# A change to a kernel

A Trainium2 kernel in raw Bass. Each change is traced through the code before it is run; then its result is given, and at the end why.

## The inputs

From the reference program:

~~~python
D_MODEL = 2048
BATCH = 1
SEQ = 512
DEPTH = 2
DEC_BATCH = 8
DEC_SEQ = 1
PAST_LEN = 512
PAGE_SIZE = 128
N_META = 16
NORM_EPS = 1e-6
POOL_WIDTH = D_MODEL // 2
POOL_WINDOWS = (2, 4, 8, 16)
POOL_GROUP = POOL_WIDTH // len(POOL_WINDOWS)
POOL_CTX = max(POOL_WINDOWS) - 1
ATTN_WIDTH = D_MODEL // 2
DA_HEADS = 8
DA_VDIM = ATTN_WIDTH // DA_HEADS
DA_QKDIM = DA_VDIM // 2
DA_SCALE = DA_QKDIM ** -0.5
ROT_DIM = DA_QKDIM // 4
ROPE_THETA = 500000.0
LAMBDA_INIT = 0.8 - 0.6 * math.exp(-0.3 * 0)
Q_BLOCK = 128
EVEN_SPLITS = [POOL_WIDTH, 2 * POOL_WIDTH, 2 * POOL_WIDTH + ATTN_WIDTH,
               2 * POOL_WIDTH + 2 * ATTN_WIDTH, 2 * POOL_WIDTH + 3 * ATTN_WIDTH]
EVEN_IN = 2 * POOL_WIDTH + 4 * ATTN_WIDTH
GLA_HEADS = 4
GLA_KW = D_MODEL // 2
GLA_VW = D_MODEL
GLA_KDIM = GLA_KW // GLA_HEADS
GLA_VDIM = GLA_VW // GLA_HEADS
GLA_RANK = 16
GLA_TAU = 16.0
GLA_CHUNK = 64
ODD_SPLITS = [GLA_KW, 2 * GLA_KW, 2 * GLA_KW + GLA_VW, 2 * GLA_KW + 2 * GLA_VW]
~~~

The reference program's inputs, by name, type and shape:

~~~text
x_prompt: float32 [1, 512, 2048]
x_sample: float32 [8, 1, 2048]
cache_k: float32 [40, 128, 8, 128]
cache_v: float32 [40, 128, 8, 128]
state_pool: float32 [8, 15, 1024]
state_gla: float32 [8, 4, 256, 512]
page_table: int32 [8, 4]
meta_tokens: float32 [16, 2048]
pre_norm_0: float32 [2048]
post_norm_0: float32 [2048]
w_in_0: float32 [2048, 6144]
pool_w_0: float32 [4, 256, 256]
pool_scale_0: float32 [1024]
lambda_q1_0: float32 [64]
lambda_k1_0: float32 [64]
lambda_q2_0: float32 [64]
lambda_k2_0: float32 [64]
subln_0: float32 [128]
w_out_0: float32 [2048, 2048]
pre_norm_1: float32 [2048]
post_norm_1: float32 [2048]
w_in_1: float32 [2048, 6160]
gla_wa2_1: float32 [16, 1024]
gla_ba_1: float32 [1024]
gla_norm_1: float32 [512]
w_out_1: float32 [2048, 2048]
~~~

## The kernel

This version passes the check below. Parts that the changes do not touch are left out, as marked.

~~~python
from contextlib import ExitStack
import numpy as np
import concourse.bass as bass
from concourse import mybir
F32 = mybir.dt.float32
F32R = mybir.dt.float32r
I32 = mybir.dt.int32
ALU = mybir.AluOpType
ACT = mybir.ActivationFunctionType
AX = mybir.AxisListType
P = 128
D = 2048
KT = D // P
HC = KT // 2
META, SEQ, NB = 16, 512, 8
TP = META + SEQ
T = TP + NB
TH = T // 2
# ... lines 19 to 26 left out
CTX = 15
GH, GK, GV, RANK, TAU = 4, 256, 512, 16, 16.0
# ... lines 29 to 38 left out
    def __init__(self, sem, phases, by=1):
        self.sem, self.by, self.start, self.names, start = sem, by, {}, {}, 0
# ... lines 41 to 46 left out
    def before(self, phase, name, i=0):
# ... lines 48 to 122 left out
def build(nc, A, O, n_both, n_first, n_second):
    y_prompt, y_sample, k_prompt, v_prompt, pool_prompt, gla_prompt, k_sample, v_sample, pool_sample, gla_sample = O
    ctx = ExitStack()
    with ctx:
        def sb(name, shape, dt=F32, where=ctx):
            return where.enter_context(nc.sbuf_tensor(name, shape, dt))
        def sem(name):
            return ctx.enter_context(nc.semaphore(name))
        h_dram = nc.dram_tensor("h_residual", [2, KT, P, T], F32, kind="Internal").ap()
        q_dram = nc.dram_tensor("q_sample_rows", [PAIRS, NB, 2 * P], F32, kind="Internal").ap()
        sn_dram = nc.dram_tensor("new_key_scores", [PAIRS, NB, 4], F32, kind="Internal").ap()
# ... lines 134 to 142 left out
        rstd = sb("rstd", [P, 2, TH])
        tz = sb("tz", [P, 2, TH])
        te = sb("te", [P, 2, TH])
# ... lines 146 to 149 left out
        rstdf = rstd[:].rearrange("p a t -> p (a t)")
        proj = [ctx.enter_context(nc.psum_tensor(f"proj{i}", [P, 2, 512], F32)) for i in range(2)]
        score = ctx.enter_context(nc.psum_tensor("score", [P, 1024], F32))
        scratch = [ctx.enter_context(nc.psum_tensor(f"scratch{i}", [P, 512], F32)) for i in range(2)]
        banks = [proj[0][:, 0, :], proj[0][:, 1, :], proj[1][:, 0, :], proj[1][:, 1, :],
                 score[:, 0:512], score[:, 512:1024], scratch[0][:], scratch[1][:]]
        s_const, s_rows = sem("s_const"), sem("s_rows")
        s_tok, s_diag = sem("s_tok"), sem("s_diag")
        s_xin = [sem(f"s_xin{i}") for i in range(5)]
        s_xt = sem("s_xt")
        s_xd, s_xa = sem("s_xd"), sem("s_xa")
        s_raw = [sem("s_raw0"), sem("s_raw1")]
        s_hi, s_lo = sem("s_hi"), sem("s_lo")
        s_tile = sem("s_tile")
        s_evac = sem("s_evac")
        s_xhi, s_x = sem("s_xhi"), sem("s_x")
        s_sq, s_acc = sem("s_sq"), sem("s_acc")
        s_ss, s_rstd = sem("s_ss"), sem("s_rstd")
        s_hst, s_hld = sem("s_hst"), sem("s_hld")
        s_yt, s_hn = sem("s_yt"), sem("s_hn")
        s_yout = [sem("s_yout"), sem("s_yout_first")]
        s_fH, s_hc, s_fT, s_res, s_zero = sem("s_fH"), sem("s_hc"), sem("s_fT"), sem("s_res"), sem("s_zero")
        s_lam, s_v = sem("s_lam"), sem("s_v")
        s_a, s_vc = sem("s_a"), sem("s_vc")
        s_full = sem("s_full")
        s_fd, s_fa = sem("s_fd"), sem("s_fa")
        s_store = sem("s_store")
        full = Signal(s_full, [("pair", PAIR_JOBS, PAIRS), ("head", HEAD_JOBS, GH)])
        free_d = Signal(s_fd, [("credit", "ab", 1), ("pair", BY_DVE["pair"], PAIRS), ("head", BY_DVE["head"], GH)])
        free_a = Signal(s_fa, [("credit", "ab", 1), ("pair", BY_ACT["pair"], PAIRS), ("head", BY_ACT["head"], GH)])
        def freed(phase, job, i):
            return (free_a if job in BY_ACT[phase] else free_d).at(phase, job, i)
        def freed_back(phase, job, i):
            sig = free_a if job in BY_ACT[phase] else free_d
            names = sig.names[phase]
            return sig.sem, i * len(names) + (sig.start[phase] + names.index(job) + 1 - len(names))
        def bank_of(phase, job):
            return scratch[JOBS[phase].index(job) % 2]
        class Chain:
            def __init__(self, sem, eng):
                self.sem, self.eng, self.base, self.n, self.i, self.per = sem, eng, 0, 0, None, 0
            def enter(self, i, per):
                self.base += self.n
                self.n, self.i, self.per = 0, i, per
            def leave(self, times):
                assert self.n == self.per, (self.n, self.per)
                self.base += self.per * times
                self.n, self.i = 0, None
            def link(self, ins):
                self.mark(ins)
                self.eng.wait_ge(self.sem, self.value())
            def mark(self, ins):
                ins.then_inc(self.sem, 1)
                self.n += 1
            def value(self):
                return self.base + self.n + (0 if self.i is None else self.i * self.per)
        sig = lambda name, *phases, by=1: Signal(sem(name), phases, by)
        score_ready = sig("scores_ready", ("pair", SCORES, PAIRS))
        max_ready = sig("max_ready", ("pair", ATTN, PAIRS))
        exp_done = sig("exp_done", ("credit", "a", 1), ("pair", ATTN, PAIRS))
        pd_ready = sig("pd_ready", ("pair", ATTN, PAIRS))
        rope_ready = sig("rope_ready", ("pair", ["qA", "kA", "qB", "kB"], PAIRS))
        osq_ready = sig("osq_ready", ("pair", ["A", "B", "s"], PAIRS))
        ro_ready = sig("ro_ready", ("pair", ["A", "B", "s"], PAIRS), ("head", ["o"], GH))
        sigmoid_ready = sig("sigmoid_ready", ("pair", ["gA", "gB", "p0", "p1"], PAIRS), ("head", ["g0", "g1", "g2", "g3"], GH))
        s_qk, s_kout = sem("s_qk"), sem("s_kout")
        s_vout = [sem("s_vout0"), sem("s_vout1")]
        s_sg, s_pw, s_uout = sem("s_sg"), sem("s_pw"), sem("s_uout")
        s_qb = [sem(f"s_qb{i}") for i in range(KB)]
        s_kv = [sem(f"s_kv{i}") for i in range(KB)]
        s_prod, s_kred = sem("s_prod"), sem("s_kred")
        s_snr, s_sns, s_sn = sem("s_snr"), sem("s_sns"), sem("s_sn")
        s_d, s_mix = sem("s_d"), sem("s_mix")
        s_init = sem("s_init")
        s_qblk = sem("s_qblk")
        s_c1 = sem("s_c1")
        s_lr = sem("s_lr")
        s_zg, s_ga, s_g = sem("s_zg"), sem("s_ga"), sem("s_g")
        s_refs, s_last = sem("s_refs"), sem("s_last")
        chunks = [str(c) for c in range(5)]
        dq_ready = sig("dq_ready", ("head", chunks, GH))
        dec_ready = sig("decays_ready", ("head", chunks, GH))
# ... lines 232 to 238 stand in the diff
        s_so = sem("s_so")
        s_sout = [sem("s_sout0"), sem("s_sout1")]
        s_gout, s_gsq, s_gadd, s_gadd2 = sem("s_gout"), sem("s_gsq"), sem("s_gadd"), sem("s_gadd2")
        s_srow = sem("s_srow")
        s_head = sem("s_head")
        stage = ExitStack()
        xin = [sb(f"xin{i}", [P, D], where=stage) for i in range(5)]
        rows = sb("rows", [85, P], where=stage)
        stage.close()
        stage = ExitStack()
        sb0 = lambda name, shape, dt=F32: sb(name, shape, dt, stage)
        first = sb0("first", [P, n_first])
        causal, rot = first[:, 0:P], first[:, P:2 * P]
        cos, sin = first[:, 256:256 + T], first[:, 256 + T:256 + 2 * T]
        o = 256 + 2 * T
        tsel, tmask, tmap = first[:, o:o + 16], first[:, o + 16:o + 32], first[:, o + 32:o + 34]
        ssel, smap = first[:, o + 34:o + 50], first[:, o + 50:o + 52]
        counts = first[:, o + 52:o + 116].rearrange("p (g t) -> p g t", g=4)
        qT = [sb0(f"qT{i}", [P, T]) for i in range(2)]
        kT = [sb0(f"kT{i}", [P, T]) for i in range(2)]
        qblk = sb0("qblk", [P, 2 * TAIL])
        ktok = sb0("ktok", [P, TT, P])
        qk_tok = sb0("qk_tok", [32, 2, 2, P])
        vtok = [sb0(f"vtok{i}", [P, TT + 1, P]) for i in range(2)]
        vs = sb0("vs", [P, 2, NB])
        probw = sb0("probw", [P, 2 * (16 + TP)])
        pd = sb0("pd", [P, T])
        pdT = [sb0(f"pdT{i}", [P, 512]) for i in range(2)]
        oT = sb0("oT", [P, T])
        kv = [sb0(f"kv{i}", [P, NPG, 2 * P]) for i in range(KB)]
        qb = [sb0(f"qb{i}", [P, 2 * P]) for i in range(KB)]
        sall = sb0("sall", [P, NPG, 4 * NB])
        sprob = sb0("sprob", [4 * NB, 512])
        pds = sb0("pds", [P, 96])
        vrow = sb0("vrow", [P, 4 * P])
        enew = sb0("enew", [4 * NB, 2 * NB])
        small = sb0("small", [P, 48])
        small2 = sb0("small2", [P, 48])
        ub = sb0("ub", [P, 2, 16 + T])
        pw = sb0("pw", [P, 2, 256])
        spool = sb0("spool", [NB * CTX, 256])
        utok = sb0("utok", [32, 256])
        lam4 = sb0("lam4", [P, 4, 64])
        lam = sb0("lam", [P, 8])
        pages = sb0("pages", [1, NB * NPG], I32)
        maskr = sb0("maskr", [P, 2, P], F32R)
        prob = probw[:, 0:2 * TP].rearrange("p (m t) -> p m t", m=2)
        win = [probw[:, 0:16 + TP], probw[:, 16 + TP:2 * (16 + TP)]]
        stage.close()
        stage = ExitStack()
        sb1 = lambda name, shape, dt=F32: sb(name, shape, dt, stage)
        hbuf = sb1("hbuf", [P, KT, T])
        acc = sb1("acc", [P, T])
        ybuf = sb1("ybuf", [P, 11, 4, P])
        stage.close()
        stage = ExitStack()
        lower = sb1("lower", [P, n_second])
# ... lines 296 to 303 stand in the diff
        gv = sb1("gv", [P, TT + 1, GV])
        eq = sb1("eq", [P, 2, P])
        ek = sb1("ek", [P, 2, KLEN])
        ed = sb1("ed", [P, 2, P])
        el = sb1("el", [P, 2, P])
        kd = sb1("kd", [P, GK])
        kdt = sb1("kdt", [P, GK])
        st = sb1("st", [P, P])
        state = sb1("state", [P, 2, GV])
        og = sb1("og", [P, 4, T])
        refs = sb1("refs", [P, 2, 17])
        lastr = sb1("lastr", [P, 2, 5])
        elast = sb1("elast", [P, 2, 5])
        eg = sb1("eg", [P, 2, NB])
        sst = [sb1(f"sst{i}", [P, 2, GV]) for i in range(2)]
        vb = [sb1(f"vb{i}", [P, GV]) for i in range(2)]
        stage.close()
        w_in0, w_out0, w_in1, w_out1 = A["w_in_0"], A["w_out_0"], A["w_in_1"], A["w_out_1"]
        eps, one = stat[:, 0:1], stat[:, 1:2]
        score2 = score[:].rearrange("p (b n) -> p b n", b=2)
        sq_of = [tzf, tef]
        def tile_at(buf, i, a=0, b=T):
            return buf[:, bass.ds(i, 1), a:b].rearrange("p o t -> p (o t)")
        def wchunk(w, col, kc, width=P):
            return w[kc * HC * P:(kc + 1) * HC * P, bass.ds(col, width)].rearrange("(k p) n -> p k n", p=P)
        def pair_col(i, g):
            base = {"q": C_Q, "k": C_K, "v": C_V, "g": C_AG, "u": C_U, "p": C_PG}[PAIR_TILES[i][0]]
            return (g + 1) * 256 + (base + P * (PAIR_TILES[i][1] in "B1") - 256)
        def head_col(i, s):
            kind, j = HEAD_TILES[i][0], int(HEAD_TILES[i][1])
            base, step = {"q": (G_Q, GK), "k": (G_K, GK), "v": (G_V, GV), "g": (G_G, GV)}[kind]
            return (s + 1) * step + (base + P * j - step)
        def y_buffer(i):
            i %= 15
            return wraw[:, i // 2, 4 * (i % 2):4 * (i % 2) + 4, :] if i < 4 else ybuf[:, i - 4]
        def pieces(i):
            two = [(scratch[0][:], scratch[1][:]), (proj[1][:, 0, :], proj[1][:, 1, :]),
                   (proj[0][:, 0, :], proj[0][:, 1, :]), (score[:, 0:512], score[:, 512:1024])]
            return two[i % 4]
        block = ctx.enter_context(nc.Block())
        @block.sync
        def _(sp):
            def load(n, kc, w, col, width=P):
                src = wchunk(w, col, kc, width)
                sp.wait_ge(s_lo, 2 * n + kc + 1)
                sp.dma_start(wraw[:, kc, :, 0:width], src).then_inc(s_raw[kc], 16)
            xp, xs, mt = A["x_prompt"][0], A["x_sample"].rearrange("b s d -> (b s) d"), A["meta_tokens"]
            sp.dma_start(both[:], A["both"]).then_inc(s_const, 16)
            sp.dma_start(xin[0][0:META, :], mt).then_inc(s_xin[0], 16)
            sp.dma_start(xin[0][META:P, :], xp[0:P - META, :]).then_inc(s_xin[0], 16)
            sp.dma_start(xin[4][0:TAIL, :], xp[SEQ - TAIL:SEQ, :]).then_inc(s_xin[4], 16)
            sp.dma_start(xin[4][TAIL:TB, :], xs).then_inc(s_xin[4], 16)
            for tt in range(1, TT):
                sp.dma_start(xin[tt][:], xp[tt * P - META:(tt + 1) * P - META, :]).then_inc(s_xin[tt], 16)
            load(0, 0, w_in0, pair_col(0, 0))
            load(0, 1, w_in0, pair_col(0, 0))
            sp.dma_start(pool_sample[:, 0:CTX - 1, :], A["state_pool"][:, 1:CTX, :]).then_inc(s_store, 16)
            sp.wait_ge(s_xd, 14)
            sp.wait_ge(s_xa, 6)
            sp.wait_ge(s_tok, 5)
            sp.wait_ge(s_cols, 1)
            sp.dma_start(first[:], A["first"]).then_inc(s_c0, 16)
            sp.dma_start(pages[:], A["page_table"].rearrange("b (o n) -> o (b n)", o=1)).then_inc(s_c0, 16)
            for i, name in enumerate(("lambda_q1_0", "lambda_k1_0", "lambda_q2_0", "lambda_k2_0")):
                sp.dma_start(lam4[:, i, :], A[name].rearrange("(o n) -> o n", o=1).to_broadcast([P, 64])).then_inc(s_c0, 16)
            ck = A["cache_k"].rearrange("n p h e -> n p (h e)")
            cv = A["cache_v"].rearrange("n p h e -> n p (h e)")
            def pair(g, skip=0):
                def pages_of(cache, b):
                    page = [sp.value_load(pages[0:1, b * NPG + pg:b * NPG + pg + 1], min_val=0, max_val=PHYS - 1) for pg in range(NPG)]
                    return [cache[bass.ds(p, 1), :, bass.ds(g * 256, 256)].rearrange("o p d -> p (o d)") for p in page]
                def fetch(cache, b, ready, src=None):
                    src = src or pages_of(cache, b)
                    sp.wait_ge(*ready)
                    for pg in range(NPG):
                        sp.dma_start(kv[b % KB][:, pg, :], src[pg]).then_inc(s_kv[b % KB], 16)
                def fetch_q(b):
                    sp.dma_start(qb[b % KB][:], q_dram[bass.ds(g, 1), b, :].to_broadcast([P, 2 * P])).then_inc(s_qb[b % KB], 16)
                for c in range(skip, 24):
                    load(12 * g + c // 2, c % 2, w_in0, pair_col(c // 2, g))
                    if c == 14:
                        sp.wait_ge(s_qk, 96 * g + 97)
                    for b in QUERY_FETCH.get(c, ()):
                        if b >= KB:
                            sp.wait_ge(s_prod, 8 * g + b - KB + 1)
                        fetch_q(b)
                    for b in KEY_FETCH.get(c, ()):
                        if c == 12 and b == 0:
                            sp.wait_ge(s_c0, 96)
                        fetch(ck, b, (s_kred, 8 * g + b - KB + 1) if b >= KB else free_d.before("pair", BY_DVE["pair"][0], g))
                    values = VALUE_FETCH.get(c, ())
                    if c == 23:
                        late = [pages_of(cv, b) for b in values]
                    for b in values:
                        if b < KB:
                            fetch(cv, b, (s_kred, 8 * g + b + KB + 1))
                        else:
                            fetch(cv, b, full.at("pair", "V0", g), late[b - KB])
                    if skip and c == 5:
                        sp.dma_start(h_dram[0].rearrange("k p t -> p k t"), mix[:]).then_inc(s_hst, 16)
                    if c == 13:
                        dst = sn_dram[bass.ds(g, 1)].rearrange("o b c -> (o b) c")
                        sp.wait_ge(s_snr, g + 2)
                        sp.dma_start(dst, small2[TAIL:TB, 0:4]).then_inc(s_sns, 16)
                    if c == 14:
                        src = sn_dram[bass.ds(g, 1)].rearrange("o b (c e) -> (o b c) e", e=1)
                        sp.wait_ge(s_sns, g * 16 + 16)
                        sp.dma_start(small2[0:4 * NB, 40:41], src).then_inc(s_sn, 16)
            pair(0, skip=2)
            with sp.Fori(1, PAIRS) as g:
                pair(g)
            def out_proj(n0, w, i):
                for par in range(2):
                    for kc in range(2):
                        load(n0 + par + 2 * i, kc, w, 256 * (i + 1) + (P * par - 256))
            with sp.Fori(0, KT // 2) as i:
                out_proj(N_OUT0, w_out0, i)
            for kc in range(2):
                load(N_LR, kc, w_in1, G_LR, RANK)
            def head(s):
                for c in range(24):
# ... lines 425 to 433 stand in the diff
                out_proj(N_OUT1, w_out1, i)
            yp, ys = y_prompt[0], y_sample.rearrange("b s d -> (b s) d")
            for i in range(20):
                kq, tt, buf = i // 5, i % 5, y_buffer(i)
                f = slice(kq * 512, (kq + 1) * 512)
                sp.wait_ge(s_res, i + 1)
                cut = lambda a, b: buf[a:b].rearrange("p k e -> p (k e)")
                if tt == 0:
                    sp.dma_start(yp[0:P - META, f], cut(META, P)).then_inc(s_yout[i < 5], 16)
                elif tt < TT:
                    sp.dma_start(yp[tt * P - META:(tt + 1) * P - META, f], cut(0, P)).then_inc(s_yout[i < 5], 16)
                else:
                    sp.dma_start(yp[SEQ - TAIL:SEQ, f], cut(0, TAIL)).then_inc(s_yout[i < 5], 16)
                    sp.dma_start(ys[:, f], cut(TAIL, TB)).then_inc(s_yout[i < 5], 16)
            sp.wait_ge(s_yout[0], 16 * 18)
            sp.wait_ge(s_yout[1], 16 * 6)
            sp.wait_ge(s_store, 16)
            sp.wait_ge(s_hst, 16 + 16 * KT)
        @block.gpsimd
        def _(pool):
            def lo(c, slot, width=P):
                kc = slot % 2
                pool.wait_ge(s_hi, c + 1)
                pool.tensor_tensor(wlo[:, slot, :, 0:width], wraw[:, kc, :, 0:width],
                                   whi[:, slot, :, 0:width].bitcast(F32), ALU.subtract).then_inc(s_lo, 1)
            def accumulate(r, j, k):
                pool.wait_ge(s_sq, (r - 1) * KT + k + 1)
                if isinstance(k, int) and k == 0:
                    pool.tensor_copy(acc[:], sq_of[j]).then_inc(s_acc, 1)
                else:
                    pool.wait_ge(s_acc, (r - 1) * KT + k)
                    pool.tensor_tensor(acc[:], acc[:], sq_of[j], ALU.add).then_inc(s_acc, 1)
            pool.sem_inc(s_lo, 2)
            lo(0, 0)
            lo(1, 1)
            def pair(g):
                for s in range(24):
                    lo(24 * g + s + 2, (s + 2) % 4)
            with pool.Fori(0, PAIRS) as g:
                pair(g)
            def out_proj(r, n0, i, par, last=False, narrow=False):
                n, slot = n0 + 2 * i + par, (2 * (n0 + par) + 2) % 4
                if not last:
                    for kc in range(2):
                        lo(2 * n + 2 + kc, slot + kc, RANK if narrow else P)
                if not (last or narrow):
                    accumulate(r, par, 2 * i + par)
            for par in range(2):
                out_proj(1, N_OUT0, 0, par)
            with pool.Fori(1, KT // 2 - 1) as i:
                for par in range(2):
                    out_proj(1, N_OUT0, i, par)
            out_proj(1, N_OUT0, KT // 2 - 1, 0)
            out_proj(1, N_OUT0, KT // 2 - 1, 1, narrow=True)
            for kc in range(2):
                lo(2 * N_HEAD + kc, (2 * N_HEAD + kc) % 4)
            with pool.Fori(0, GH) as s:
                for c in range(24):
                    lo(24 * s + 2 * N_HEAD + c + 2, (2 * N_HEAD + c + 2) % 4)
                    if c == 22:
                        pool.wait_ge(s_gsq, 2 * s + 1)
                        for x, y in ((gq[:, 0, 0:TP], gq[:, 1, 0:TP]), (gk[:, 0, 0:TP], gk[:, 1, 0:TP])):
                            pool.tensor_tensor(x, x, y, ALU.add).then_inc(s_gadd, 1)
                        pool.wait_ge(s_gadd, 3 * s + 2)
                        pool.tensor_tensor(gq[:, 0, 0:TP], gq[:, 0, 0:TP], gk[:, 0, 0:TP], ALU.add).then_inc(s_gadd, 1)
            for par in range(2):
                out_proj(3, N_OUT1, 0, par)
            with pool.Fori(1, KT // 2 - 1) as i:
                for par in range(2):
                    out_proj(3, N_OUT1, i, par)
            out_proj(3, N_OUT1, KT // 2 - 1, 0)
            out_proj(3, N_OUT1, KT // 2 - 1, 1, last=True)
        @block.scalar
        def _(act):
            chain = Chain(s_a, act)
            def split(n, kc, par, width=P):
                act.wait_ge(s_raw[kc], n * 16 + 16)
                act.wait_ge(s_tile, n + 1)
                act.activation(whi[:, 2 * par + kc, :, 0:width], wraw[:, kc, :, 0:width], ACT.Copy).then_inc(s_hi, 1)
            def square(r, j, k, src, ready=None):
                if not (isinstance(k, int) and r == 1 and k < 2):
                    act.wait_ge(s_acc, (r - 1) * KT + k - 1)
                act.activation(sq_of[j] if src.shape[1] == T else (tz, te)[j][:], src, ACT.Square).then_inc(s_sq, 1)
            def finish_rms(r):
                act.wait_ge(s_ss, r + 1)
                chain.link(act.activation(rstd[:], score2[:, :, 0:TH], ACT.Ln, scale=1.0 / D, bias=eps))
                act.activation(rstd[:], rstd[:], ACT.Exp, scale=-0.5).then_inc(s_rstd, 1)
# ... lines 521 to 545 left out
            act.wait_ge(s_cols, 1)
# ... lines 547 to 682 left out
            def out_proj(r, n0, i, par, last=False, narrow=False):
                n = n0 + 2 * i + par
                if not last:
                    for kc in range(2):
                        split(n + 1, kc, (n0 + par + 1) % 2, RANK if narrow else P)
                act.wait_ge(s_tile, n + 3)
                square(r, par, 2 * i + par, proj[(n0 + par) % 2][:, :, 0:TH])
# ... lines 690 to 850 left out
        def _(pe):
# ... lines 852 to 855 left out
            def chunk(n, par, kc):
# ... lines 857 to 860 left out
                for a in range(2):
                    for k in range(HC):
                        x = slice(a * TH, (a + 1) * TH)
                        kt = kc * HC + k
                        out = proj[par][:, a, 0:TH]
# ... lines 866 to 870 left out
            def first_tile(n, par, stage):
                pe.wait_ge(s_evac, n + 1)
                for i, kt in enumerate(X_ORDER[stage]):
# ... lines 874 to 878 left out
                    for a in range(2):
                        x = slice(a * TH, (a + 1) * TH)
                        out = proj[par][:, a, 0:TH]
# ... lines 882 to 885 left out
            def sum_squares(r):
                pe.wait_ge(s_acc, KT * r - 1)
                for a in range(2):
                    matmul(score2[:, a, 0:TH], ones, acc[:, a * TH:(a + 1) * TH], stop=False)
                pe.wait_ge(s_sq, KT * r)
                for a in range(2):
                    last = matmul(score2[:, a, 0:TH], ones, te[:, a, :], start=False)
# ... lines 893 to 896 left out
            for i in range(20):
# ... lines 898 to 901 left out
                if i == 7:
                    pe.wait_ge(s_rows, 16 * 8)
                    transpose(banks[7][:, 0:85], rows[:, :]).then_inc(s_v, 1)
                    pe.wait_ge(s_cols, 1)
# ... lines 906 to 910 left out
            def token_rstd():
                pe.wait_ge(s_diag, 1)
                for a in range(2):
                    last = matmul(score2[:, a, 0:TH], ones, tz[:, a, :])
                last.then_inc(s_ss, 1)
            def pair(g):
                n0 = 12 * g
                def job(name):
# ... lines 919 to 924 left out
                    return scratch[k % 2]
                def done(last):
                    last.then_inc(s_full, 1)
                def run(op):
# ... lines 929 to 951 left out
                    if kind in ("RQ", "RK"):
                        a = int(op[2])
                        pe.wait_ge(s_c0, 96)
                        pe.wait_ge(s_evac, n0 + 2 * hb + (kind == "RK") + 3)
                        done(matmul(out[:, 0:TH], rot, tz[:, a, :]))
# ... lines 957 to 1019 left out
                    elif kind == "PO":
# ... lines 1021 to 1023 left out
                        for k in range(2):
                            last = matmul(out[:, 0:TH], pw[:, k, j * P:(j + 1) * P], ub[:, k, META + a * TH:META + (a + 1) * TH],
# ... lines 1026 to 1072 left out
            for k in range(KT):
                pe.wait_ge(s_sq, KT + k + 1)
                for a in range(2):
                    last = matmul(score2[:, a, 0:TH], ones, (tz, te)[k % 2][:, a, :], start=k == 0, stop=k == KT - 1)
# ... lines 1077 to 1079 left out
                for a in range(2):
                    x, out = slice(a * TH, (a + 1) * TH), scratch[a][0:RANK, 0:TH]
                    matmul(out, wlo[:, w[0], w[1], 0:RANK], xhi[:, k, x], start=k == 0, stop=False)
                    matmul(out, whi[:, w[0], w[1], 0:RANK], xlo[:, k, x], start=False, stop=False)
                    lr = matmul(out, whi[:, w[0], w[1], 0:RANK], xhi[:, k, x], start=False, stop=k == KT - 1)
# ... lines 1085 to 1088 left out
                for a in range(2):
                    x, out = slice(a * TH, (a + 1) * TH), proj[1][:, a, 0:TH]
# ... lines 1091 to 1096 left out
            def head(s):
                n0 = N_HEAD + 12 * s
                def job(name):
# ... lines 1100 to 1105 left out
                    return scratch[k % 2]
                def done(last):
                    last.then_inc(s_full, 1)
                def run(op):
# ... lines 1110 to 1121 left out
                    if op[0] == "G":
                        j, a = int(op[1]), int(op[2])
                        pe.wait_ge(s_lr, 2)
                        pe.wait_ge(s_wa2, s * 16 + 16)
                        done(matmul(out[:, 0:TH], wa2[:, j * P:(j + 1) * P], lrT[:, a * TH:(a + 1) * TH]))
# ... lines 1127 to 1187 left out
            def token_sums(src, start):
                for tt in range(TT + 1):
                    w = P if tt < TT else TB
                    last = matmul(score[0:w, tt:tt + 1], src[:, tt * P:tt * P + w], ones[:, 0:1], start=start and tt == 0, stop=not start)
                return last
            def turned(bank, i, src):
                kq, tt = i // 5, i % 5
                w = P if tt < TT else TB
                for k in range(4):
                    last = transpose(bank[0:w, k * P:(k + 1) * P], src[:, 4 * kq + k, tt * P:tt * P + w])
# ... lines 1198 to 1220 left out
        def _(dve):
            chain = Chain(s_vc, dve)
            link = chain.link
            def evac(n, par, dst, scale=None):
                dve.wait_ge(s_tile, n + 3)
                src = proj[par][:, :, 0:TH]
                if scale is None:
                    dve.tensor_tensor(dst, src, rstd[:], ALU.mult).then_inc(s_evac, 1)
                else:
                    dve.scalar_tensor_tensor(out=dst, in0=src, scalar=scale, in1=rstd[:], op0=ALU.mult, op1=ALU.mult).then_inc(s_evac, 1)
# ... lines 1231 to 1245 left out
            for i in list(range(0, 12, 2)) + list(range(12, 20)):
# ... lines 1247 to 1251 left out
                if i == 4:
                    dve.wait_ge(s_v, 1)
                    link(dve.tensor_copy(cols[:, 0:85], banks[7][:, 0:85]))
                    dve.tensor_scalar(cols[:, SUBG8:SUBG8 + 1], cols[:, SUBG:SUBG + 1], 1.0 - LAM_INIT, None, ALU.mult).then_inc(s_cols, 1)
                    dve.wait_ge(s_cols, 1)
            x_lo("in0", 0, 12, PRE0)
            dve.wait_ge(s_c0, 96)
# ... lines 1259 to 1269 left out
            dve.tensor_copy(rstd[:], score2[:, :, 0:TH]).then_inc(s_rstd, 1)
# ... lines 1271 to 1280 left out
            def pair(g):
# ... lines 1282 to 1289 left out
                def rope_end(op, x, dst):
                    for a in range(2):
                        c = slice(a * TH, (a + 1) * TH)
                        dve.wait_ge(*full.at("pair", f"{op}{a}{x}", g))
                        dve.tensor_tensor(te[:, a, :], bank_of("pair", f"{op}{a}{x}")[:, 0:TH], sin[:, c], ALU.mult).then_inc(s_fd, 1)
# ... lines 1295 to 1324 left out
                def probs_out(t, hb):
                    x, buf = "AB"[hb], pdT[(5 * hb + t) % 2]
                    dve.wait_ge(*full.at("pair", f"PT{t}{x}", g))
                    src = bank_of("pair", f"PT{t}{x}")
                    if t < TT:
                        dve.tensor_copy(buf[:, 0:(t + 1) * P], src[:, 0:(t + 1) * P]).then_inc(s_fd, 1)
                    else:
                        dve.tensor_copy(buf[:, 0:TT * TAIL], src[:, 0:TT * TAIL])
                        dve.tensor_copy(buf[0:TAIL, TT * TAIL:(TT + 1) * TAIL], src[0:TAIL, TT * TAIL:(TT + 1) * TAIL]).then_inc(s_fd, 1)
# ... lines 1334 to 1357 left out
                def pooled_rows():
                    w = 2 << g
                    dve.wait_ge(*full.at("pair", "SG", g))
                    src = bank_of("pair", "SG")[:, 0:2 * NB * CTX].rearrange("p (b r) -> p b r", r=CTX)
                    dve.tensor_reduce(small[:, 16:32], src[:, :, CTX - (w - 1):CTX], AX.X, ALU.add).then_inc(s_fd, 1)
                def window_means():
                    w = 2 << g
                    dve.wait_ge(*full.at("pair", "UT", g))
                    for j in range(2):
                        u = ub[:, j, 0:META + TP]
                        src, x = u, 1
                        for step in range(g + 1):
                            dst = win[step % 2]
                            link(dve.tensor_tensor(dst[:, 16:], src[:, 16:], src[:, 16 - x:META + TP - x], ALU.add))
                            if step < g:
                                link(dve.memset(dst[:, 0:16], 0.0))
                            src, x = dst, 2 * x
                        link(dve.tensor_tensor(small2[:, 16:32], src[:, 16:32], counts[:, g, :], ALU.mult))
                        link(dve.tensor_tensor(small2[:, 16:32], small2[:, 16:32], u[:, 16:32], ALU.subtract))
                        link(dve.scalar_tensor_tensor(out=u[:, 32:], in0=src[:, 32:], scalar=1.0 / w, in1=u[:, 32:], op0=ALU.mult, op1=ALU.subtract))
# ... lines 1378 to 1409 left out
                def sample_values():
                    dve.wait_ge(*full.at("pair", "W", g))
                    src = bank_of("pair", "W").rearrange("p (i n) -> p i n", i=2)
                    for h in range(2):
                        x = os.rearrange("p (i b h) -> p i b h", i=2, h=2)[:, :, :, h]
                        last = dve.tensor_tensor(x, x, src[:, :, (P + 1) * h:(P + 1) * h + 97:32], ALU.add)
                    last.then_inc(s_fd, 1)
                def pooled_out(j):
                    k = 2 * g + j
                    for a in range(2):
                        dve.wait_ge(*full.at("pair", f"PO{j}{a}", g))
                        m = mix[:, k, a * TH:(a + 1) * TH]
                        dve.scalar_tensor_tensor(out=m, in0=bank_of("pair", f"PO{j}{a}")[:, 0:TH], scalar=cols[:, PSC + k:PSC + k + 1],
# ... lines 1423 to 1441 left out
                        dve.wait_ge(s_hst, 16)
                        gate("gA", mix[:, HC + 2 * g, :])
                    if s == 13:
                        evac(n0 + 6, 0, tz[:])
                        link(dve.tensor_copy(vs[:, 1, :], tzf[:, TP:T]))
                    if s == 15:
                        dve.wait_ge(*full.at("pair", "VT1B", g))
                        evac(n0 + 7, 1, tz[:])
                        mix_head(0)
                    if s in (17, 19):
                        evac(n0 + 8 + (s - 17) // 2, (s - 17) // 2, ub[:, (s - 17) // 2, META:].rearrange("p (a t) -> p a t", a=2))
                    if s in (21, 23):
                        evac(n0 + 10 + (s - 21) // 2, (s - 21) // 2, tz[:])
                    for hb, s0 in ((0, 8), (1, 16)):
                        t = s - s0
                        if 1 <= t <= 3: probs_out(t - 1, hb)
                        if t == 5:
                            probs_out(3, hb)
                            probs_out(4, hb)
                        if 2 <= t <= 4: output(t - 2, hb)
                        if t == 6:
                            output(3, hb)
                            output(4, hb)
                        if t == 3: tail_queries(hb)
                        if 0 <= t <= 4:
                            maxima(t, hb)
                            combine(t, hb)
                    if s == 10: own_key_scores()
                    if s == 16:
                        pooled_rows()
                        gate("gB", mix[:, HC + 2 * g + 1, :])
                    for b in KEY_SUM.get(s, ()):
                        key_sums(b)
                    if s == 16: sample_scores()
                    if s == 17: sample_softmax()
                    if s == 18: sample_probs()
                    if s == 19: value_rows(0)
                    if s == 21: window_means()
                    if s == 22:
                        value_rows(1)
                        gate("p0", mix[:, 2 * g, :])
                        pooled_out(0)
                    if s == 23:
                        last_pair = g == PAIRS - 1
                        if last_pair:
                            x_lo("out0", 0, 2)
                        sample_values()
                        if last_pair:
                            x_lo("out0", 2, 4)
                        mix_head(1)
                        sample_mix()
                        if last_pair:
                            dve.sem_inc(s_mix, 1)
                        gate("p1", mix[:, 2 * g + 1, :])
                        pooled_out(1)
            for g in range(PAIRS):
                pair(g)
            x_lo("out0", 4, KT)
            def out_stage(r, n0, post):
                with dve.Fori(0, KT // 2) as i:
                    for par in range(2):
                        k = 2 * i + par
                        dst = tile_at(mix, k).rearrange("p (a t) -> p a t", a=2)
                        gain = cols[:, bass.ds(2 * i + (post + par), 1)]
                        dve.wait_ge(s_sq, 2 * i + ((r - 1) * KT + par + 1))
                        dve.tensor_scalar(dst, proj[(n0 + par) % 2][:, :, 0:TH], gain, None, ALU.mult).then_inc(s_evac, 1)
                dve.wait_ge(s_evac, n0 + KT + 2)
            def scaled(r, k):
                dve.tensor_tensor(mix[:, k, :], mix[:, k, :], rstdf, ALU.mult).then_inc(s_yt, 1)
            def add_residual(r, k):
                dve.wait_ge(s_yt, r * KT + k + 1)
                dve.wait_ge(s_hld, 16 * r + 16)
                dve.tensor_tensor(mix[:, k, :], mix[:, k, :], hbuf[:, k, :], ALU.add).then_inc(s_hn, 1)
            out_stage(1, N_OUT0, POST0)
            dve.wait_ge(s_rstd, 2)
            dve.sem_inc(s_evac, 1)
            for k in range(KT + 2):
                if k < KT:
                    scaled(0, k)
                if 1 <= k <= KT:
# ... lines 1522 to 1535 stand in the diff
                n0 = N_HEAD + 12 * s
                def two(buf, j):
                    return buf[:, j, :].rearrange("p (a t) -> p a t", a=2)
                def gate(v):
                    dve.wait_ge(*sigmoid_ready.at("head", f"g{v}", s))
                    link(dve.tensor_tensor(tile_at(mix, 4 * s + v), tzf, tef, ALU.mult))
                def decay_logits(j):
                    for a in range(2):
                        dve.wait_ge(*full.at("head", f"G{j}{a}", s))
                        dve.tensor_scalar(gb[:, j, a * TH:(a + 1) * TH], bank_of("head", f"G{j}{a}")[:, 0:TH],
                                          ba_col(s, j), None, ALU.add).then_inc(s_fd, 1)
                    dve.wait_ge(*free_d.at("head", f"G{j}1", s))
                    dve.sem_inc(s_zg, 1)
                def ba_col(s, j):
                    return cols[:, bass.ds(2 * s + (BA + j), 1)]
                def running_sums(j):
                    dve.wait_ge(s_ga, 2 * s + j + 1)
                    dve.scalar_tensor_tensor(out=gb[:, j, :], in0=gb[:, j, :], scalar=0.0, in1=tef, op0=ALU.min, op1=ALU.subtract).then_inc(s_g, 1)
                    dve.wait_ge(s_g, 2 * s + j + 1)
                    for c in range(TT + 1):
                        w = P if c < TT else TAIL
                        x = gb[:, j, c * P:c * P + w]
                        last = dve.tensor_tensor_scan(x, ones[:, 0:w], x, 0.0, ALU.mult, ALU.add)
                    link(last)
                def references():
                    k = 1.0 / TAU
                    dve.tensor_scalar(refs[:, :, 0:16], gb[:, :, 15:TT * P:SUB], k, None, ALU.mult)
                    dve.tensor_scalar(refs[:, :, 16:17], gb[:, :, TT * P + 7:TT * P + 8], k, None, ALU.mult)
                    dve.tensor_scalar(lastr[:, :, 0:4], gb[:, :, P - 1:TT * P:P], k, None, ALU.mult)
                    dve.tensor_scalar(lastr[:, :, 4:5], gb[:, :, TP - 1:TP], k, None, ALU.mult).then_inc(s_refs, 1)
                    dve.wait_ge(s_refs, s + 1)
                def distances(c):
                    if c < TT:
                        x = gb[:, :, c * P:(c + 1) * P].rearrange("p j (i t) -> p j i t", t=SUB)
                        dve.tensor_tensor(eq[:].rearrange("p j (i t) -> p j i t", t=SUB), x, x[:, :, :, 15:16].to_broadcast([P, 2, 4, SUB]),
                                          ALU.subtract).then_inc(dq_ready.sem, 1)
                    else:
                        x = gb[:, :, TT * P:TP]
                        dve.tensor_tensor(eq[:, :, 0:TAIL], x, x[:, :, 7:8].to_broadcast([P, 2, TAIL]), ALU.subtract).then_inc(dq_ready.sem, 1)
                def factors(c):
                    c0, w = c * P, P if c < TT else TAIL
                    dve.wait_ge(*dec_ready.at("head", str(c), s))
                    dve.tensor_tensor(eq[:, :, 0:w], eq[:, :, 0:w], gq[:, :, c0:c0 + w], ALU.mult)
                    dve.tensor_tensor(el[:, :, 0:w], el[:, :, 0:w], gk[:, :, c0:c0 + w], ALU.mult)
                    for i in range(4 if c < TT else 1):
                        m = SUB * (i + 1) if c < TT else TAIL
                        x = ek[:, :, KOFF[i]:KOFF[i] + m]
                        last = dve.tensor_tensor(x, x, gk[:, :, c0:c0 + m], ALU.mult)
                    last.then_inc(fac_ready.sem, 1)
                def query_decay(c):
                    c0, w = c * P, P if c < TT else TAIL
                    dve.wait_ge(*ed_exp.at("head", str(c), s))
                    dve.tensor_tensor(ed[:, :, 0:w], ed[:, :, 0:w], gq[:, :, c0:c0 + w], ALU.mult).then_inc(ed_ready.sem, 1)
                def masked(c):
                    w = P if c < TT else TAIL
                    src = bank_of("head", f"SK{c}")
                    dve.wait_ge(*full.at("head", f"SK{c}", s))
                    for i in range(4 if c < TT else 1):
                        m, n = (SUB * (i + 1), SUB) if c < TT else (TAIL, TAIL)
                        x = slice(SUB * i, SUB * i + n)
                        dve.tensor_tensor(st[0:m, x], src[0:m, x], lower[0:m, x], ALU.mult)
                    dve.tensor_copy((kd if c < TT else kdt)[0:w, :], src[0:w, P:3 * P]).then_inc(s_fd, 1)
                def update(c):
                    for j in range(2):
                        dve.wait_ge(*full.at("head", f"SU{c}{j}", s))
                        src = bank_of("head", f"SU{c}{j}")
                        if c == 0:
                            dve.tensor_copy(state[:, j, :], src[:]).then_inc(s_fd, 1)
                        else:
                            dve.scalar_tensor_tensor(out=state[:, j, :], in0=state[:, j, :], scalar=elast[:, j, c:c + 1], in1=src[:],
                                                     op0=ALU.mult, op1=ALU.add).then_inc(s_fd, 1)
                def new_state(b):
                    i = b % 2
                    dve.wait_ge(s_sdec, 8 * s + b + 1)
                    dve.wait_ge(s_vb[i], 64 * s + 16 * (b // 2 + 1))
                    for j in range(2):
                        last = dve.scalar_tensor_tensor(out=sst[i][:, j, :], in0=vb[i][:], scalar=gk[:, j, TP + b:TP + b + 1], in1=sst[i][:, j, :],
                                                        op0=ALU.mult, op1=ALU.add)
                    last.then_inc(s_snew, 1)
                for c in range(24):
# ... lines 1616 to 1712 left out
_OUTS = [(1, SEQ, D), (NB, 1, D), (1, TP, NH, P), (1, TP, NH, P), (1, CTX, 1024), (1, GH, GK, GV),
         (NB, 1, NH, P), (NB, 1, NH, P), (NB, CTX, 1024), (NB, GH, GK, GV)]
# ... lines 1715 to 1729 left out
~~~

## The check

Each version is built for the chip and then run in the instruction-level simulator with its race detector on. The run must end, and the outputs must be finite and agree with the reference within bounds. A version can fail by a data race, a semaphore race, a deadlock, NaN or inf, wrong values, a read of memory that it has not written, or a refusal by the build. The simulator fills memory that was never written with NaN and refuses most reads of bytes that still belong to an earlier tile.

## Change 1, to the kernel above

~~~diff
--- before.py
+++ after.py
@@ -232,7 +232,7 @@
         fac_ready = sig("factors_ready", ("head", chunks, GH))
         ed_exp = sig("ed_exp", ("head", chunks[1:], GH))
         ed_ready = sig("ed_ready", ("head", chunks[1:], GH))
-        s_c0, s_wa2, s_cols = sem("s_c0"), sem("s_wa2"), sem("s_cols")
+        s_c0, s_wa2, s_cols, s_wpad = sem("s_c0"), sem("s_wa2"), sem("s_cols"), sem("s_wpad")
         s_maskr = sem("s_maskr")
         s_vs, s_vb = sem("s_vs"), [sem("s_vb0"), sem("s_vb1")]
         s_st, s_sdec, s_snew = [sem("s_st0"), sem("s_st1")], sem("s_sdec"), sem("s_snew")
@@ -296,8 +296,8 @@
         fold = lower[:, P:P + NB]
         qd = sb1("qd", [P, 2, 32 * NB])
         srow = tef[:, 0:GV]
-        lrT = sb1("lrT", [RANK, T])
-        wa2 = sb1("wa2", [RANK, GK])
+        lrT = sb1("lrT", [P, T])
+        wa2 = sb1("wa2", [P, GK])
         gq = sb1("gq", [P, 2, T])
         gk = sb1("gk", [P, 2, T])
         gb = sb1("gb", [P, 2, T])
@@ -425,9 +425,10 @@
                     load(N_HEAD + c // 2 + 12 * s, c % 2, w_in1, head_col(c // 2, s))
                     if c == 2:
                         sp.wait_ge(s_hn, KT)
+                        sp.wait_ge(s_wpad, 1)
                         src = A["gla_wa2_1"][:, bass.ds((s + 1) * GK - GK, GK)]
                         sp.wait_ge(*freed_back("head", "G11", s))
-                        sp.dma_start(wa2[:], src).then_inc(s_wa2, 16)
+                        sp.dma_start(wa2[0:RANK, :], src).then_inc(s_wa2, 16)
             with sp.Fori(0, GH) as s:
                 head(s)
             with sp.Fori(0, KT // 2) as i:
@@ -1522,14 +1523,16 @@
                     add_residual(0, k - 1)
                 if k >= 2:
                     x_lo("in1", k - 2, k - 1, PRE1)
+            dve.memset(wa2[:], 0.0).then_inc(s_wpad, 1)
             dve.wait_ge(s_rstd, 3)
+            dve.memset(lrT[:], 0.0)
             dve.memset(st[:], 0.0)
             dve.memset(kdt[:], 0.0)
             dve.memset(gv[:, TT, :], 0.0)
             link(dve.memset(qd[:], 0.0))
             dve.wait_ge(s_tile, N_LR + 3)
             for a in range(2):
-                dve.tensor_tensor(lrT[:, a * TH:(a + 1) * TH], scratch[a][0:RANK, 0:TH], rstd[0:RANK, a, :], ALU.mult).then_inc(s_lr, 1)
+                dve.tensor_tensor(lrT[0:RANK, a * TH:(a + 1) * TH], scratch[a][0:RANK, 0:TH], rstd[0:RANK, a, :], ALU.mult).then_inc(s_lr, 1)
             dve.wait_ge(s_c1, 16)
             dve.wait_ge(s_hst, 16 + 16 * KT)
             def head(s, last_head=False):
~~~

### Trace

1. The diff, hunk by hunk.
 - Hunk 1 adds one semaphore, `s_wpad`, beside `s_c0, s_wa2, s_cols`.
 - Hunk 2 changes `lrT` from `[RANK, T]` to `[P, T]` and `wa2` from `[RANK, GK]` to `[P, GK]`, that is from 16 to 128 partitions.
 - Hunk 3 adds `sp.wait_ge(s_wpad, 1)` to head c == 2 on the sync engine and narrows the load's destination to `wa2[0:RANK, :]`.
 - Hunk 4 adds `dve.memset(wa2[:], 0.0).then_inc(s_wpad, 1)` before the wait on `s_rstd` 3 and `dve.memset(lrT[:], 0.0)` after it, and narrows the `lrT` write to rows 0:RANK.

2. Space and layout. Per partition `lrT` is 536 * 4 = 2144 bytes and `wa2` is 256 * 4 = 1024 bytes, before and after. A [16, N] tensor already reserves its bytes on all 128 partitions, so no later `sb1` buffer moves. What is new is that partitions 16 to 127 of these bytes are now in use.

3. Whose bytes are those in other stages? Each stage starts again at the same base, so `lower`, `qd`, `lrT`, `wa2` lie over the start of `hbuf`, which is 16 * 2144 = 34304 bytes. `n_second` is not printed; at the 136 columns that `fold` implies as a minimum, `lrT` begins near 544 + 2048 = 2592 and `wa2` near 4736, about `hbuf` tiles 1 and 2. Even with a considerably larger `lower` they stay inside `hbuf`. `acc` and `ybuf` come after it.

4. Does the `wa2` memset destroy residual data still to be read? The reads are `mix[:, k, :] + hbuf[:, k, :]` in `add_residual(0, k-1)`. The loop `range(KT + 2)` gives k = 0..17:
 - At k = 0 only `scaled` runs.
 - At k = 1 `add_residual(0, 0)` runs.
 - At k = 16 `add_residual(0, 15)` runs, the last read.
 - At k = 17 only `x_lo` for tile 15 runs.

 The memset stands after the loop on the same engine. The Trainium skill states that VectorE's queue is strict FIFO and that the next operation starts only once the pipe has emptied, though it warns that this does not make a same-engine read after write visible. The case here is a write after reads. At least one `x_lo` also stands between; its body is left out. Likely closed, if a wait in that body covers the reads.

5. Could the load of `hbuf` land after the memset? Every `add_residual` waits `s_hld` 16*r + 16, which is 16 for r = 0, so the load has landed before the memset. The store of the new residual is behind `s_hst` 16 + 16*KT; its issuer is left out. The printed sum goes to `mix`, not `hbuf`, and the printed reads of `hbuf` in this phase are all VectorE's. Nothing printed lets another engine touch these bytes then.

6. Why is the `wa2` memset placed before `s_rstd` 3, and is that early? That wait protects the buffers lying over `acc`: the squares sum is read by the tensor engine in `sum_squares`. `wa2` lies under `hbuf`, not `acc`, so the wait is not needed for it. The `lrT` memset is behind it anyway.

7. The load of `wa2`. The sync engine waits `s_hn` KT, `s_wpad` 1, then the freed value of G11, then starts the DMA into rows 0:16. `s_wpad` is raised by the memset itself, on completion, so the zeroes are in place before the DMA writes rows 0..15. For s = 0, 1, 2, 3 the value 1 stays reached, with no clear printed and one increment only, so exactly one event meets it. Later heads overwrite rows 0:16 only; rows 16:128 stay zero through the heads.

8. Does the new wait close a cycle? Suspicion: VectorE may need a weight tile that the sync engine only loads after c == 2. Before the wait the engine has issued N_LR both halves, then c = 0, 1 of tile N_HEAD and c = 2, the first half of N_HEAD + 1. The memset needs the residual loop with `x_lo("in1", ...)`, whose body is left out; it prepares the low part of the input to the N_LR product. The blocked load is the second half of N_HEAD + 1. Its `split` waits `s_tile` N_HEAD + 2. Tile n is complete at `s_tile` n + 3, so this is the completion of tile N_HEAD - 1, the tile before the heads, which needs all `in1` tiles first. Thus the blocked load lies downstream of `x_lo`, not upstream. The memset also precedes VectorE's waits on `s_rstd` 3 and `s_tile` N_LR + 3, so no tile product past that loop has to arrive first. No cycle appears.

9. The `lrT` rows. Order on VectorE: memset `lrT`, `st`, `kdt`, `gv[:, TT, :]`, then `link(dve.memset(qd[:], 0.0))`, whose wait holds until the `qd` memset completes, with four operations in order before it. Then `wait_ge(s_tile, N_LR + 3)`, then the two writes to `lrT[0:RANK, 0:268]` and `[0:RANK, 268:536]`. The overlapping zero write of rows 0:16 is therefore finished before the real values land. Both halves together cover T = 536.

10. Operands of that write: output, `scratch[a][0:RANK, 0:TH]` and `rstd[0:RANK, a, :]` all start at partition 0, with 16 partitions and 268 columns each. One input is PSUM and one SBUF, within the rule of at most one PSUM tensor input for VectorE. Both memsets are full-partition fp32 writes to SBUF. Legal.

11. The readers. `matmul(out[:, 0:TH], wa2[:, j * P:(j + 1) * P], lrT[:, a * TH:(a + 1) * TH])` now has contraction 128, stationary [128, 128], moving [128, 268], output [128, 268], which is 1072 bytes in one bank. Before it stand `wait_ge(s_lr, 2)` and `wait_ge(s_wa2, s * 16 + 16)`. `s_lr` 2 needs both VectorE writes, which follow the memset through the `qd` link. `s_wa2` 16 needs the DMA, which followed `s_wpad`. So rows 16..127 of both operands are written zeroes, under their new names, before the first read. The added terms are 0 * 0, finite, and the sum over the first 16 rows is unchanged.

12. Next head's `wa2` overwrite against this head's reads: `freed_back("head", "G11", s)` waits for the previous head's G11 to be evacuated, after the last of the four G products. Rows 16:128 are not rewritten at all.

13. The end. The second residual load reuses `hbuf` over `wa2` and `lrT`. It writes all 128 partitions, rows 0:16 included, so the order that it needs against the G products is the same for the wider rows. The issuing lines are left out; the diff adds no later reader.

14. Weighing. No fault was found. The riskiest new access is the early `wa2` memset over the `hbuf` bytes; against the load it is closed by `dve.wait_ge(s_hld, 16 * r + 16)`, and its order after the reads in `add_residual` rests on the left-out body of `x_lo`. The next riskiest is the DMA into zeroed rows, closed by `sp.wait_ge(s_wpad, 1)`. What remains open is in lines left out: the body of `x_lo` and the issuer of the `hbuf` loads. The forecast is a pass.

Verdict before the run: it passes the check (chance of passing: 92 in 100).

### Result

The version passed the check. It also gave the right result on a Trainium2 chip.

## Why change 1 passed

A near version was refused by the build:

~~~text
AssertionError: tensor_tensor partition size mismatch: AP[0] has 128 partitions, AP[1] has 16 partitions
  line 1730, in kernel: build(nc, aps, outs, *[t.shape[1] for t in tables])
  line 1221, in build: @block.vector
  line 1535, in _: dve.tensor_tensor(lrT[:, a * TH:(a + 1) * TH], scratch[a][0:RANK, 0:TH], rstd[0:RANK, a, :], ALU.mult).then_inc(s_lr, 1)
~~~

From that version to this one:

~~~diff
--- before.py
+++ after.py
@@ -1533,5 +1533,5 @@
             dve.wait_ge(s_tile, N_LR + 3)
             for a in range(2):
-                dve.tensor_tensor(lrT[:, a * TH:(a + 1) * TH], scratch[a][0:RANK, 0:TH], rstd[0:RANK, a, :], ALU.mult).then_inc(s_lr, 1)
+                dve.tensor_tensor(lrT[0:RANK, a * TH:(a + 1) * TH], scratch[a][0:RANK, 0:TH], rstd[0:RANK, a, :], ALU.mult).then_inc(s_lr, 1)
             dve.wait_ge(s_c1, 16)
             dve.wait_ge(s_hst, 16 + 16 * KT)
~~~

In the near version the widening broke at the product that fills `lrT`. With `lrT` now `[P, T]`, a bare `lrT[:, ...]` names 128 partitions, while `scratch[a][0:RANK, 0:TH]` and `rstd[0:RANK, a, :]` name 16. The near version did that and the build refused it: "AP[0] has 128 partitions, AP[1] has 16 partitions". The rule, from the message: a `tensor_tensor` must name equal partition counts. The only differing line writes `lrT[0:RANK, a * TH:(a + 1) * TH]`, so all three operands have 16.

That leaves rows 16 to 127 to other writers, since the product `matmul(out[:, 0:TH], wa2[:, j * P:(j + 1) * P], lrT[:, a * TH:(a + 1) * TH])` now contracts over 128 rows. `dve.memset(lrT[:], 0.0)` fills them; the later `link(dve.memset(qd[:], 0.0))` waits before the 16 real rows are written, and the matmul waits `s_lr` 2. For `wa2`, `dve.memset(wa2[:], 0.0).then_inc(s_wpad, 1)` is ordered before the load by `sp.wait_ge(s_wpad, 1)`, and the matmul waits `s_wa2`. The padding rows add 0 times 0. What would happen without either memset was not run.

The trace in hindsight. The forecast was right. Step 10 decided the build, by counting 16 partitions on all three operands; steps 7, 9 and 11 closed the zero rows.

Step 4 is false in "the next operation starts only once the pipe has emptied": the Trainium skill adds that a next operation that is not held starts earlier. The step's conclusion still stands, since the version passed with the race detector on.

Step 6 is false in saying that the wait on `s_rstd` 3 protects the buffers over `acc`. By the printed counts the first `sum_squares` read of `acc` belongs to `s_rstd` 2, which VectorE has already waited for, and the sum behind `s_rstd` 3 reads `(tz, te)[k % 2]`. Its conclusion, that the `wa2` memset does not need that wait, stands.

Steps 4 and 8 on `x_lo`, step 5 on the store of the new residual and step 13 on the second residual load rested on left-out lines. The pass settles, for the simulator, that no cycle or race arose there; the right result on the chip is separate evidence.

To carry over. When a tile is widened to 128 partitions for a matmul, check that every elementwise write into it is still sliced to its inputs' partition count, and that the padding rows are zeroed before the matmul, by a memset that is ordered before the real write where it also covers the real rows.
